# A change to a kernel

A Trainium2 kernel in raw Bass. Each change is traced through the code before it is run; then its result is given, and at the end why.

## The inputs

From the reference program:

~~~python
D_MODEL = 1024
BATCH = 1
SEQ = 1024
DEPTH = 1
DEC_BATCH = 8
DEC_SEQ = 8
PAST_LEN = 1024
PAGE_SIZE = 128
ATT_HEAD_DIM = 64
ATT_GROUPS = ((128, 1), (512, 4), (2048, 16))
N_ATT_GROUPS = 3
ATT_HEADS_PER_GROUP = 4
ATT_HEADS = N_ATT_GROUPS * ATT_HEADS_PER_GROUP
ATT_WIDTH = ATT_HEADS * ATT_HEAD_DIM
ATT_OUT_WIDTH = ATT_HEADS_PER_GROUP * ATT_HEAD_DIM
ATT_BLOCK = 128
ALIBI_MAX_EXP = 8.0
HG_HEADS = 4
HG_DK = 128
HG_DV = 128
HG_KW = HG_HEADS * HG_DK
HG_VW = HG_HEADS * HG_DV
HG_CHUNK = 64
PEER_HEADS = 8
PEER_NKEYS = 128
PEER_EXPERTS = PEER_NKEYS * PEER_NKEYS
PEER_DHALF = 128
PEER_DQ = 2 * PEER_DHALF
PEER_TOPK = 16
PEER_BLOCK = 256
N_MOD = 6
NORM_EPS = 1e-6
IN_SPLITS = (ATT_WIDTH, ATT_WIDTH, ATT_WIDTH, HG_KW, HG_VW, HG_KW, HG_VW, D_MODEL, D_MODEL)
IN_COLS = sum(IN_SPLITS)
kernel_name = "hybrid_dilated_attn_hgrn2_peer_adaln_step"
F32 = jnp.float32
_drawn_inputs = setup_inputs
def setup_inputs(seed: int = 0) -> dict:
    key = jax.random.key(seed)
    ks = jax.random.split(key, 32)
    def nrm(k, shape, scale):
        return jax.random.normal(k, shape, F32) * scale
    def buf_shape(window):
        return (DEPTH, DEC_BATCH, min(window, PAST_LEN), ATT_HEADS_PER_GROUP, ATT_HEAD_DIM)
    D = D_MODEL
    return {
        "x_prompt": nrm(ks[0], (BATCH, SEQ, D), 1.0),
        "x_sample": nrm(ks[1], (DEC_BATCH, DEC_SEQ, D), 1.0),
        "cache_k0": nrm(ks[2], buf_shape(ATT_GROUPS[0][0]), 1.0),
        "cache_v0": nrm(ks[3], buf_shape(ATT_GROUPS[0][0]), 1.0),
        "cache_k1": nrm(ks[4], buf_shape(ATT_GROUPS[1][0]), 1.0),
        "cache_v1": nrm(ks[5], buf_shape(ATT_GROUPS[1][0]), 1.0),
        "cache_k2": nrm(ks[6], buf_shape(ATT_GROUPS[2][0]), 1.0),
        "cache_v2": nrm(ks[7], buf_shape(ATT_GROUPS[2][0]), 1.0),
        "state_hgrn": nrm(ks[8], (DEPTH, DEC_BATCH, HG_HEADS, HG_DK, HG_DV), 0.3),
        "c_prompt": nrm(ks[9], (BATCH, D), 1.0),
        "c_sample": nrm(ks[10], (DEC_BATCH, D), 1.0),
        "ada_w": nrm(ks[11], (DEPTH, D, N_MOD * D), 0.5 * D ** -0.5),
        "ada_b": nrm(ks[12], (DEPTH, N_MOD * D), 0.02),
        "norm1_g": 1.0 + nrm(ks[13], (DEPTH, D), 0.02),
        "w_in": nrm(ks[14], (DEPTH, D, IN_COLS), D ** -0.5),
        "w_att_branch": nrm(ks[15], (DEPTH, ATT_OUT_WIDTH, D), ATT_OUT_WIDTH ** -0.5),
        "w_hg_branch": nrm(ks[16], (DEPTH, HG_VW, D), HG_VW ** -0.5),
        "w_out": nrm(ks[17], (DEPTH, D, D), D ** -0.5),
        "hg_lower_bound": nrm(ks[18], (DEPTH + 1, HG_KW), 0.1),
        "hg_norm_g": 1.0 + nrm(ks[19], (DEPTH, HG_DV), 0.02),
        "norm2_g": 1.0 + nrm(ks[20], (DEPTH, D), 0.02),
        "peer_wq": nrm(ks[21], (DEPTH, D, PEER_HEADS * PEER_DQ), D ** -0.5),
        "peer_subkeys": nrm(ks[22], (DEPTH, PEER_HEADS, 2, PEER_NKEYS, PEER_DHALF), PEER_DHALF ** -0.5),
        "peer_u": nrm(ks[23], (DEPTH, PEER_EXPERTS, D), D ** -0.5),
        "peer_v": nrm(ks[24], (DEPTH, PEER_EXPERTS, D), 0.5),
        "final_norm_g": 1.0 + nrm(ks[25], (D,), 0.02),
    }
def setup_inputs(seed=0):
    import zlib
    import numpy as np
    out = dict(_drawn_inputs(seed))
    spreads = {}
    factors = {'norm1_g': 2.856, 'hg_norm_g': 8.0, 'norm2_g': 17.681, 'final_norm_g': 7.749}
    for name, (base, spread) in spreads.items():
        noise = np.random.default_rng([zlib.crc32(name.encode()), seed]).standard_normal(out[name].shape)
        drawn = base * np.exp(spread * noise) if base else spread * noise
        out[name] = __import__('jax').numpy.asarray(drawn.astype(out[name].dtype))
    for name, factor in factors.items():
        out[name] = (out[name] * factor).astype(out[name].dtype)
    return out
~~~

## The kernel

This version passes the check below. Parts that the changes do not touch are left out, as marked.

~~~python
from contextlib import ExitStack
import numpy as np
import concourse.bass as bass
from concourse import mybir
F32 = mybir.dt.float32
F16 = mybir.dt.float16
U32 = mybir.dt.uint32
ALU = mybir.AluOpType
ACT = mybir.ActivationFunctionType
AX = mybir.AxisListType.X
P = 128
D = 1024
# ... lines 13 to 15 left out
NS = NB * NT
TOK = SEQ + NS
PT = SEQ // P
EPS = 1e-6
GROUPS = ((128, 1), (512, 4), (1024, 16))
HPG, DH = 4, 64
GW = HPG * DH
AW = len(GROUPS) * GW
HH, HK = 4, 128
HW = HH * HK
CH = 32
NCH = P // CH
HEADS, KEYS, TOPK, DHALF = 8, 128, 16, 128
# ... lines 29 to 103 left out
class Ordered:
    def __init__(self, eng, sem):
        self.eng, self.sem, self.base, self.n = eng, sem, 0, 0
    def turn(self, i, steps, start):
        self.base, self.n = i * steps + start, 0
    def __call__(self, ins):
        ins.then_inc(self.sem, 1)
        self.n += 1
        self.eng.wait_ge(self.sem, self.base + self.n)
# ... lines 113 to 117 left out
        for name, (shape, dtype) in SCRATCH.items():
            kind = scratch_kind if isinstance(scratch_kind, str) else scratch_kind(name)
            t[name] = nc.dram_tensor(name, shape, dtype, kind=kind).ap()
    def c(self, name, rows=P):
        a, n = AT[name]
        return self.const[0:rows, a:a + n]
    def sem(self, name):
        handle = self.nc.alloc_semaphore(name=name)
        self.sems.append(handle)
        return handle
# ... lines 128 to 137 left out
        def _(sp):
            sp.dma_start(pr.const[:, :], pr.t["const"]).then_inc(loaded, 16)
            sp.wait_ge(loaded, 16)
SPLIT = 64.0
def first_norm(pr, h_hi, h_lo, c_t):
    nc, t = pr.nc, pr.t
    CW, CHUNKS, RING, TILES, BANKS, TMP = 512, 4, 3, PT + 1, 5, 3
    UNITS = 2 * KD + 1
# ... lines 146 to 149 left out
    x_in = [pr.sem(f"fn_xin{j}") for j in range(PT // 2 + 1)]
# ... lines 151 to 153 left out
        sb = lambda name, shape, dt=F32: cx.enter_context(nc.sbuf_tensor(f"fn_{name}", shape, dt))
# ... lines 155 to 160 left out
        junk = sb("junk", [P, D])
        ssq, mean, log, root, factor, rstd = (sb(n, [P, TILES]) for n in ("ssq", "mean", "log", "root", "factor", "rstd"))
        rows, vecs = sb("rows", [3 * KD, P]), sb("vecs", [P, 3 * KD])
# ... lines 164 to 168 left out
        block = cx.enter_context(nc.Block("first_norm"))
# ... lines 170 to 185 left out
        def _(pool):
            pool.dma_start(rows[0:2 * KD, :], t["ada_b"][0, 0:2 * D].rearrange("(k p) -> k p", p=P)).then_inc(v_in, 16)
            pool.dma_start(rows[2 * KD:3 * KD, :], t["norm1_g"][0].rearrange("(k p) -> k p", p=P)).then_inc(v_in, 16)
# ... lines 189 to 215 left out
                tr = nc.tensor.transpose(p_c[:, k, 0:9], c9[:, k * P:(k + 1) * P], pr.c("ident")[0:9, 0:9])
# ... lines 217 to 326 left out
MOD_IN = 16 * (1 + NB)
def load_modulation(pr, eng, buf, ix, landed):
    cols = slice(ix * D, (ix + 1) * D)
    eng.dma_start(buf[0][:, :], pr.t["mod"][0, cols].partition_broadcast(P)).then_inc(landed, 16)
    for b in range(NB):
        eng.dma_start(buf[1][b * NT:(b + 1) * NT, :], pr.t["mod"][1 + b, cols].partition_broadcast(NT)).then_inc(landed, 16)
# ... lines 333 to 336 left out
    for g, (w, _) in enumerate(GROUPS):
# ... lines 338 to 354 left out
def project_attend(pr, h_hi, h_lo, w_v):
    nc, t = pr.nc, pr.t
    BLK, RING, BLOCKS = 8, 4, 24
    TILES = PT + 1
    CHUNKS, AHEAD_UNITS, EACH = len(NCOLS), 28, 2
# ... lines 360 to 365 left out
    w_in, stored = ([pr.sem(f"pa_{n}{s}") for s in range(2)] for n in ("win", "stored"))
    src = t["proj_n"][0:SEQ, 0:3 * AW].rearrange("s (g j c) -> s j g c", j=3, g=3)
# ... lines 368 to 393 left out
        sb = lambda name, shape, dt=F32: cx.enter_context(nc.sbuf_tensor(f"pa_{name}", shape, dt))
# ... lines 395 to 397 left out
        st = [sb(f"st{s}", [P, TILES, 512]) for s in range(2)]
# ... lines 399 to 412 left out
        block = cx.enter_context(nc.Block("project_attend"))
# ... lines 414 to 478 left out
            def turn(n):
                b = n % RING
                pe.wait_ge(qkv_in[b], landed(n))
                pe.wait_ge(qkt, n + 1)
                for j in range(4):
                    mm = nc.tensor.transpose(ps_tr[:, j, :], qkv[b][:, j // 2, (j % 2) * P:(j % 2 + 1) * P],
                                             pr.c("ident"))
                mm.then_inc(tr, 1)
# ... lines 487 to 655 left out
        def _(pool):
            pool.sem_inc(rec_free, 2)
            for n in range(BLOCKS):
                g, s = n // BLK, n % 2
                pool.wait_ge(o_done, n + 2)
                pool.wait_ge(ml_done, n + 3)
                for a, e, rows in rows_of(t["att_rec"][g, 0:SEQ].rearrange("s (h c) -> s h c", h=HPG), n):
                    pool.dma_start(rows, rec[s][a:e, :, :]).then_inc(rec_stored, 16)
                pool.wait_ge(rec_stored, transfers(n) * 16)
                pool.sem_inc(rec_free, 1)
def mixer(pr):
    nc, t = pr.nc, pr.t
    w_v = t["w_in"][0].rearrange("(k p) n -> p k n", p=P)
    with nc.sbuf_tensor("h_hi1", [P, KD, TOK], F16) as h_hi, nc.sbuf_tensor("h_lo1", [P, KD, TOK], F16) as h_lo, \
            nc.sbuf_tensor("c_t", [P, KD, 9], F32) as c_t:
# ... lines 671 to 678 left out
def attention_merge(pr, c_t):
    nc, t = pr.nc, pr.t
    (top, diff, w_done, den, rden, wn, prod, att, turned, evac, stored, tfree) = (pr.sem(f"am_{n}") for n in (
        "top", "diff", "w", "den", "rden", "wn", "prod", "att", "turned", "evac", "stored", "tfree"))
# ... lines 683 to 688 left out
    CW, FIRST, RING = 512, 2 * D, 4
    CHUNKS = (6 * D - FIRST) // CW
    cond_v = t["ada_w"][0].rearrange("(k p) n -> p k n", p=P)
    with ExitStack() as cx:
        sb = lambda name, shape: [cx.enter_context(nc.sbuf_tensor(f"am_{name}{s}", shape, F32)) for s in range(2)]
# ... lines 694 to 701 left out
        block = cx.enter_context(nc.Block("attention_merge"))
        src = t["att_rec"].rearrange("g t c -> t g c")
        sample = t["sample_rec"].rearrange("g (b h t) c -> g b h t c", h=HPG, t=NT)
        dst = t["att_t"].rearrange("(k p) t -> p k t", p=P)
        def tiles(eng, tile):
            for n in range(PT):
                tile(n, n % 2, n // 2, P)
            tile(PT, 0, PT // 2, NS)
# ... lines 710 to 776 left out
            def tile(n, s, i, rows):
                act.wait_ge(diff, n + 1)
                nc.scalar.activation(w[s][0:rows], w[s][0:rows], ACT.Exp, scale=0.125).then_inc(w_done, 1)
                if n:
                    empty(n - 1, 1 - s, P)
# ... lines 782 to 790 left out
            def tile(n, s, i, rows):
                if n:
                    chunk(n - 1)
                pe.wait_ge(att, n + 1)
                pe.wait_ge(evac, n + 1)
                for k in range(2):
                    tr = nc.tensor.transpose(ps[s][:, k, 0:rows], at[s][0:rows, k * P:(k + 1) * P],
                                             pr.c("ident")[0:rows, 0:rows])
                tr.then_inc(turned, 1)
# ... lines 800 to 812 left out
            def tile(n, s, i, rows):
                if n >= 2:
                    store(n - 2)
                pool.wait_ge(evac, n + 3)
                pool.dma_start(dst[:, :, bass.ds(n * P, rows)], at_t[s][:, :, 0:rows]).then_inc(stored, 16)
                pool.wait_ge(stored, n * 16 + 16)
                pool.sem_inc(tfree, 1)
# ... lines 820 to 824 left out
def attention_sample(pr, h_hi, h_lo, w_v):
    nc, t = pr.nc, pr.t
    loaded, zeroed, new_tr, new_t, stored = (pr.sem(f"as_{n}") for n in ("loaded", "zeroed", "newtr", "newt", "stored"))
# ... lines 828 to 833 left out
    w_hi_done, w_lo_done, filled, emptied = (pr.sem(f"as_{n}") for n in ("whi", "wlo", "filled", "emptied"))
    CHUNKS, UNITS = 2 * HW // P, 3
# ... lines 836 to 838 left out
        sb = lambda name, shape: cx.enter_context(nc.sbuf_tensor(f"as_{name}", shape, F32))
# ... lines 840 to 859 left out
        block = cx.enter_context(nc.Block("attention_sample"))
# ... lines 861 to 952 left out
                        mm = nc.tensor.transpose(ps_pt[:, kb, :], prob[:, kb * P:(kb + 1) * P], pr.c("ident"))
# ... lines 954 to 1057 left out
        def _(pool):
            pool.sem_inc(rec_free, 1)
            with pool.Fori(0, 2) as i:
                for g in range(3):
                    n = i * 3 + g
                    pool.wait_ge(rec_done, n * 3 + 3)
                    pool.dma_start(t["sample_rec"][g, bass.ds(i * P, P)], rec[:, :]).then_inc(stored, 16)
                    pool.wait_ge(stored, n * 16 + 16)
                    pool.sem_inc(rec_free, 1)
def recurrence(pr, h_hi, h_lo, w_v):
# ... lines 1068 to 1078 left out
    w_hi_done, w_lo_done, filled, emptied = (pr.sem(f"hg_{n}") for n in ("whi", "wlo", "filled", "emptied"))
    ZC, UNITS = 2 * P, 5
    with ExitStack() as cx:
        sb = lambda name, shape: cx.enter_context(nc.sbuf_tensor(f"hg_{name}", shape, F32))
# ... lines 1083 to 1102 left out
        block = cx.enter_context(nc.Block("recurrence"))
        state_in = t["state_hgrn"][0].rearrange("b h k v -> k b h v")
        state_out = t["hgrn_s"][0].rearrange("b h k v -> k b h v")
        def tiles(tile, first):
            for n in range(first, PT + 1):
                tile(n, n % 2, *((P, CH, "p") if n < PT else (NS, NT, "s")))
# ... lines 1109 to 1336 left out
        def _(pe):
            def fill(c, u, ks):
# ... lines 1339 to 1345 left out
                for j, a, width, at in spans:
                    cols = slice(j * P, (j + 1) * P)
# ... lines 1348 to 1408 left out
def mixer_merge(pr):
    nc, t = pr.nc, pr.t
    KA, KH = GW // P, HW // P
    acts_in = [pr.sem(f"mm_acts{k}") for k in range(KA + KH)]
    x_hi_done, x_lo_done, w_hi_done, w_lo_done = (pr.sem(f"mm_{n}") for n in ("xhi", "xlo", "whi", "wlo"))
    w_in = [pr.sem(f"mm_win{s}") for s in range(2)]
    z_in = [pr.sem(f"mm_zin{s}") for s in range(2)]
    (prod_a, prod_h, sig, scaled_a, scaled_h, summed, stored, m_free) = (pr.sem(f"mm_{n}") for n in (
        "proda", "prodh", "sig", "scaleda", "scaledh", "summed", "stored", "mfree"))
    with ExitStack() as cx:
        sb = lambda name, shape: cx.enter_context(nc.sbuf_tensor(f"mm_{name}", shape, F32))
# ... lines 1420 to 1426 left out
        ps_a = cx.enter_context(nc.psum_tensor("mm_psa", [P, 3 * 512], F32))
        ps_h = cx.enter_context(nc.psum_tensor("mm_psh", [P, 3 * 512], F32))
        block = cx.enter_context(nc.Block("mixer_merge"))
# ... lines 1430 to 1433 left out
        def _(sp):
            for k in range(KA + KH):
                src = t["att_t"][k * P:(k + 1) * P] if k < KA else t["oh_t"][(k - KA) * P:(k - KA + 1) * P]
# ... lines 1437 to 1501 left out
        def _(pool):
            pool.sem_inc(m_free, 2)
            with pool.Fori(0, turns) as i:
                for s in range(2):
                    n = i * 2 + s
                    pool.wait_ge(summed, n + 1)
                    pool.dma_start(t["mix_t"][bass.ds(n * P, P), :], ma[s][:, 0, :]).then_inc(stored, 16)
                    pool.wait_ge(stored, n * 16 + 16)
                    pool.sem_inc(m_free, 1)
def output_and_norm(pr, h_hi, h_lo):
    nc, t = pr.nc, pr.t
    TILES = PT + 1
    (w_hi_done, w_lo_done, m_hi_done, m_lo_done, gates_in, mod_in, gmod, product, gated, added, stored, o_free, sq, ms, ln, rexp,
     newton, scaled, h_ready, turned, hi_done, lo_done, passed) = (pr.sem(f"mo_{n}") for n in (
         "whi", "wlo", "mhi", "mlo", "gates", "modin", "gmod", "product", "gated", "added", "stored", "ofree", "sq", "ms", "ln",
         "rexp", "newton", "scaled", "hready", "turned", "hidone", "lodone", "passed"))
    w_in = [pr.sem(f"mo_win{k}") for k in range(KD)]
    in_ = [pr.sem(f"mo_in{s}") for s in range(2)]
    with ExitStack() as cx:
        sb = lambda name, shape, dt=F32: cx.enter_context(nc.sbuf_tensor(f"mo_{name}", shape, dt))
        w = [sb(f"w{s}", [P, D]) for s in range(4)]
        w_hi, w_lo = sb("whi", [P, KD, D], F16), sb("wlo", [P, KD, D], F16)
        g1, scl, shf = ([sb(f"{n}{r}", [P, D]) for r in range(2)] for n in ("g", "scl", "shf"))
        gain, junk = sb("gain", [P, D]), sb("junk", [P, D])
# ... lines 1526 to 1528 left out
        ssq, mean, log, root, factor, rstd = (sb(n, [P, TILES]) for n in ("ssq", "mean", "log", "root", "factor", "rstd"))
        ps = [cx.enter_context(nc.psum_tensor(f"mo_ps{s}", [P, D], F32)) for s in range(2)]
        p_t = [cx.enter_context(nc.psum_tensor(f"mo_pt{s}", [P, KD, P], F32)) for s in range(2)]
        block = cx.enter_context(nc.Block("output_and_norm"))
# ... lines 1533 to 1537 left out
        def _(sp):
# ... lines 1539 to 1542 left out
            def load(n):
# ... lines 1544 to 1547 left out
                src = t["x_prompt"][0][n * P:(n + 1) * P, :] if n < PT else x_s
# ... lines 1549 to 1560 left out
        def _(pe):
# ... lines 1562 to 1574 left out
            def turn(n):
                rows, s = rows_of(n), n % 2
                pe.wait_ge(h_ready, n + 1)
                if n >= 2:
                    pe.wait_ge(lo_done, n - 1)
                for k in range(KD):
                    tr = nc.tensor.transpose(p_t[s][:, k, 0:rows], h[s][0:rows, k * P:(k + 1) * P],
                                             pr.c("ident")[0:rows, 0:rows])
                tr.then_inc(turned, 1)
# ... lines 1584 to 1621 left out
        def _(dve):
# ... lines 1623 to 1628 left out
            def residual(n):
                r, s = slice(0, rows_of(n)), n % 2
                dve.wait_ge(product, n + 1)
                if n >= 2:
                    dve.wait_ge(o_free, n - 1)
                nc.vector.scalar_tensor_tensor(o[s][r, :], ps[s][r, :], 1.0 / SPLIT, g1[kind(n)][r, :],
                                               ALU.mult, ALU.mult).then_inc(gated, 1)
                dve.wait_ge(gated, n + 1)
                nc.vector.tensor_tensor(o[s][r, :], o[s][r, :], x[s][r, :], ALU.add).then_inc(added, 1)
            def low_part(n):
                rows = rows_of(n)
                cols = slice(n * P, n * P + rows)
# ... lines 1641 to 1680 left out
        def _(pool):
            pool.wait_ge(mod_in, 16 + 2 * MOD_IN)
            for n in range(TILES):
                r, s = slice(0, rows_of(n)), n % 2
                pool.wait_ge(added, n + 1)
                pool.dma_start(t["x1"][n * P:n * P + rows_of(n), :], o[s][r, :]).then_inc(stored, 16)
                pool.wait_ge(scaled, n + 1)
                pool.sem_inc(passed, 1)
                nc.gpsimd.tensor_tensor(h[s][r, :], h[s][r, :], shf[kind(n)][r, :], ALU.add).then_inc(h_ready, 1)
                pool.wait_ge(stored, n * 16 + 16)
                pool.sem_inc(o_free, 1)
WSCALE = 16.0
def score_weights(pr, wsc_hi, wsc_lo):
# ... lines 1694 to 1699 left out
    with ExitStack() as cx:
        sb = lambda name, shape: cx.enter_context(nc.sbuf_tensor(f"sw_{name}", shape, F32))
# ... lines 1702 to 1707 left out
        block = cx.enter_context(nc.Block("score_weights"))
        wq = t["peer_wq"][0].rearrange("(k p) n -> k p n", p=P)
        def part(buf, k, q):
            return buf[:, bass.ds(k, 1), q * 4 * P:(q + 1) * 4 * P].rearrange("p a n -> p (a n)")
        @block.sync
        def _(sp):
            sp.dma_start(sub[:, :, :], t["peer_subkeys"][0].rearrange("h p k d -> k (h p) d")).then_inc(sub_in, 16)
            load = lambda k, s: sp.dma_start(raw[s][:, :, :].rearrange("p j f -> p (j f)"), wq[k]).then_inc(w_in[s], 16)
            for s in range(2):
                load(s, s)
            for k in range(2, KD):
                sp.wait_ge(turned, (k - 1) * NQ)
                load(k, k % 2)
        @block.tensor
        def _(pe):
# ... lines 1723 to 1727 left out
                    mm = nc.tensor.transpose(ps_s[:, j, :], sub[:, q * 4 + j, :], pr.c("ident"))
# ... lines 1729 to 1731 left out
            def turn(k, s, q):
                pe.wait_ge(wt_done, k * NQ + q + 1)
                for j in range(4):
                    mm = nc.tensor.transpose(ps_t[q % 2][:, j, :], raw[s][:, q * 4 + j, :], pr.c("ident"))
                mm.then_inc(turned, 1)
# ... lines 1737 to 1754 left out
        def _(act):
            for q in range(NQ):
                act.wait_ge(sub_tr, q + 1)
                nc.scalar.copy(sub_tt[:, q * 4:q * 4 + 4, :], ps_s[:, :, :]).then_inc(sub_t, 1)
            act.sem_inc(product, 2)
            with act.Fori(0, KD) as k:
                for q in range(NQ):
                    act.wait_ge(turned, k * NQ + q + 1)
                    act.wait_ge(product, k * NQ + q + 1)
                    nc.scalar.copy(wt[q % 2][:, :, :], ps_t[q % 2][:, :, :]).then_inc(wt_done, 1)
        @block.vector
        def _(dve):
            with dve.Fori(0, KD) as k:
                for q in range(NQ):
                    dve.wait_ge(product, k * NQ + q + 3)
                    nc.vector.tensor_scalar(part(wsc_hi, k, q), ps_o[q % 2][:, :], SPLIT, None, ALU.mult).then_inc(hi_done, 1)
                    dve.wait_ge(hi_done, k * NQ + q + 1)
                    nc.vector.scalar_tensor_tensor(part(wsc_lo, k, q), ps_o[q % 2][:, :], SPLIT, part(wsc_hi, k, q),
                                                   ALU.mult, ALU.subtract).then_inc(lo_done, 1)
def key_scores(pr, h_hi, h_lo, wsc_hi, wsc_lo):
    nc, t = pr.nc, pr.t
    N = 2 * HEADS * KEYS
    product, evacuated, stored = pr.sem("ks_product"), pr.sem("ks_evac"), [pr.sem(f"ks_stored{s}") for s in range(2)]
    with ExitStack() as cx:
        st = [cx.enter_context(nc.sbuf_tensor(f"ks_st{s}", [P, N], F32)) for s in range(2)]
        ps = [cx.enter_context(nc.psum_tensor(f"ks_ps{s}", [P, N], F32)) for s in range(2)]
        block = cx.enter_context(nc.Block("key_scores"))
# ... lines 1782 to 1794 left out
        def _(act):
            for n in range(PT + 1):
                rows, s = (P if n < PT else NS), n % 2
                act.wait_ge(product, n + 1)
                if n >= 2:
                    act.wait_ge(stored[s], n // 2 * 16)
                nc.scalar.activation(st[s][0:rows, :], ps[s][0:rows, :], ACT.Copy, scale=1.0 / SPLIT).then_inc(evacuated, 1)
        @block.sync
        def _(sp):
            for n in range(PT + 1):
                rows, s = (P if n < PT else NS), n % 2
                sp.wait_ge(evacuated, n + 1)
                sp.dma_start(t["scores"][n * P:n * P + rows, :], st[s][0:rows, :]).then_inc(stored[s], 16)
            sp.wait_ge(stored[0], (PT // 2 + 1) * 16)
            sp.wait_ge(stored[1], PT // 2 * 16)
# ... lines 1810 to 1812 left out
AHEAD = SLOTS * PER_SLOT
BT = 8
# ... lines 1815 to 1826 stand in the diff
    u_in, ut_in, g_in, wa_in, wa_stored = two("uin"), two("utin"), two("gin"), two("wain"), two("wastored")
    v_in = two("vin")
    (u_hi_done, u_lo_done, acted, gelu_done, w_done, w_hi_done, w_lo_done, v_sc, v_hi_done, v_lo_done,
     y_done, added, ready, passed) = (pr.sem(f"ex_{n}") for n in (
         "uhi", "ulo", "acted", "gelu", "w", "whi", "wlo", "vsc", "vhi", "vlo", "y", "added", "ready",
         "passed"))
    (sc_in, sc_free, step_s, numbers_in, numbers_out, exp_in, exp_done, routed, picks_tr, pk_step, hot_eq, hot, scattered,
     evac) = (pr.sem(f"rt_{n}") for n in (
         "scin", "scfree", "step", "numin", "numout", "expin", "exp", "routed", "pickstr", "pkstep", "hoteq", "hot",
# ... lines 1836 to 1841 stand in the diff
    rows_of = lambda table, eb: t[table][0].rearrange("(a b) d -> b a d", b=KEYS)[eb]
    rows_in = lambda n: P if n < PT else NS
    SPANS = ((0, 512), (512, SEQ), (SEQ, TOK))
    bank_of = lambda c, s: (s * 2 + c, s * 2 + c, 4)[c] * 512
    with ExitStack() as cx:
        sb = lambda name, shape, dt=F32: cx.enter_context(nc.sbuf_tensor(f"ex_{name}", shape, dt))
        with ExitStack() as early:
# ... lines 1849 to 1866 left out
        acc = sb("acc", [P, PT + 1, D])
        gate = [sb(f"gate{s}", [P, TOK]) for s in range(2)]
        v = [sb(f"v{s}", [P, D]) for s in range(2)]
        with ExitStack() as late:
            sb = lambda name, shape, dt=F32: late.enter_context(nc.sbuf_tensor(f"ex_{name}", shape, dt))
            v_hi, v_lo = ([sb(f"{n}{s}", [P, D], F16) for s in range(2 * EB)] for n in ("vhi", "vlo"))
            w_both = [sb(f"wboth{s}", [P, 2 * TOK], F16) for s in range(2 * EB)]
            u = [sb(f"u{s}", [P, D]) for s in range(2)]
# ... lines 1875 to 1880 stand in the diff
                ps_p = early.enter_context(nc.psum_tensor("rt_psp", [P, 4, P], F32))
            ps_y = [late.enter_context(nc.psum_tensor(f"ex_psy{s}", [P, 512], F32)) for s in range(YB)]
            block = late.enter_context(nc.Block("experts"))
            def run(eng, half):
                half(0, None, 0)
                half(1, 0, 1, True)
                with eng.Fori(1, FIRST // 2) as i:
# ... lines 1888 to 1902 left out
            def _(sp):
# ... lines 1904 to 1906 left out
                def turn(eb, s):
                    sp.wait_ge(u_lo_done, eb + 3)
                    if not (isinstance(eb, int) and eb < 2):
                        sp.wait_ge(acted, eb * 3 + 3)
                    sp.sem_inc(turn_clear, 1)
                    for dst, src in ((ut_h, u_hi), (ut_l, u_lo)):
                        sp.dma_start_transpose(dst[s][:, :, :], src[s][:, :, :].rearrange("p k d -> p (k d)")).then_inc(ut_in[s], 16)
# ... lines 1914 to 1939 left out
                def half(g1, g2, p, kept=False):
                    if g1 is None:
                        return
                    for b in range(EB):
                        n, eb, s = g1 * EB + b, block_at(g1, b, kept), b % 2
                        if kept:
# ... lines 1946 to 1948 left out
                            sp.wait_ge(w_lo_done, n + 1)
                            sp.dma_start(wa[s][:, :], act_all[eb]).then_inc(wa_in[s], 16)
                        else:
                            if more(eb, 2):
                                load_u(eb + 2, s)
                            if more(eb, 1):
                                turn(eb + 1, 1 - s)
                        if isinstance(g1, int) and g1 + b == 0:
# ... lines 1957 to 1959 left out
                        sp.dma_start(gate[s][:, :].rearrange("p (m t) -> p m t", t=RUN), gates[eb]).then_inc(g_in[s], 16)
# ... lines 1961 to 1966 stand in the diff
                def half(g1, g2, p, kept=False):
                    if g1 is None:
                        return
                    for b in range(EB):
                        eb, s, k = g1 * EB + b, b % 2, EB * p + b
                        pool.wait_ge(v_in[s], (eb - s) * 8 + 16)
                        pool.sem_inc(passed, 1)
                        nc.gpsimd.tensor_scalar(v[s][:, :], v[s][:, :], SPLIT, None, ALU.mult).then_inc(v_sc, 1)
                        pool.wait_ge(v_sc, eb + 1)
                        pool.sem_inc(passed, 1)
                        if not (isinstance(g1, int) and g1 < 2):
                            pool.wait_ge(y_done, (g1 - 1) * len(UNITS))
                            pool.sem_inc(passed, 1)
                        nc.gpsimd.tensor_copy(v_hi[k][:, :], v[s][:, :]).then_inc(v_hi_done, 1)
# ... lines 1981 to 1986 stand in the diff
                def split(eb, s):
# ... lines 1988 to 1990 left out
                    nc.scalar.activation(u_hi[s][:, :, :], u[s][:, :].rearrange("p (k d) -> p k d", k=KD), ACT.Copy, scale=SPLIT)\
                        .then_inc(u_hi_done, 1)
                def gelu(eb, s):
                    for c, (a, e) in enumerate(SPANS):
                        act.wait_ge(acted, eb * 3 + c + 7)
                        nc.scalar.activation(wa[s][:, a:e], ps_a[:, bank_of(c, s):bank_of(c, s) + e - a],
                                             ACT.Gelu_apprx_tanh, scale=1.0 / SPLIT).then_inc(gelu_done, 1)
# ... lines 1998 to 2010 left out
                def expand(n):
                    r = rows_in(n)
                    act.wait_ge(numbers_in, n + 1)
                    for e in range(2):
                        src = ixf[0:r].rearrange("p (h e) k -> p e h k", e=2)[:, e]
# ... lines 2016 to 2036 left out
                def half(g1, g2, p, kept=False):
                    for b in range(EB) if g1 is not None else ():
                        n, eb, s, k = g1 * EB + b, block_at(g1, b, kept), b % 2, EB * p + b
                        if not kept:
                            if more(eb, 2):
                                split(eb + 2, s)
                            if isinstance(g1, int) and n < 2:
                                act.wait_ge(wa_stored[s], AHEAD // 2 * 16)
                            act.wait_ge(w_lo_done, n + 1)
                            gelu(eb, s)
                        act.wait_ge(w_done, n + 3)
                        if not (isinstance(g1, int) and g1 < 2):
# ... lines 2049 to 2054 stand in the diff
                step = Ordered(dve, step_s)
                own = Ordered(dve, pk_step)
                STEPS = 23
                V.tensor_copy(iota_h[:, :, :], pr.c("iota128").unsqueeze(2).broadcast_to([P, KEYS, INNER])).then_inc(ready, 1)
                V.tensor_copy(ranks[:, :, :], pr.c("iota16").unsqueeze(2).broadcast_to([P, TOPK, TOPK])).then_inc(ready, 1)
                dve.wait_ge(ready, 2)
                dve.sem_inc(u_lo_done, 2)
                dve.sem_inc(w_done, 2)
                dve.sem_inc(w_lo_done, 2)
                dve.sem_inc(added, YB)
                def split(eb, s):
                    dve.wait_ge(u_hi_done, eb + 1)
                    V.scalar_tensor_tensor(u_lo[s][:, :, :].rearrange("p k d -> p (k d)"), u[s][:, :], SPLIT,
                                           u_hi[s][:, :, :].rearrange("p k d -> p (k d)"), ALU.mult, ALU.subtract)\
                        .then_inc(u_lo_done, 1)
                def picks(n):
# ... lines 2071 to 2073 left out
                    src = lambda c: ps_p[:, c, 0:r].rearrange("p (g t) -> p g t", t=BT)
# ... lines 2075 to 2186 left out
                def half(g1, g2, p, kept=False):
                    for b in range(EB):
                        if g1 is not None:
# ... lines 2190 to 2192 left out
                            else:
                                if more(eb, 2):
                                    split(eb + 2, s)
                                dve.wait_ge(gelu_done, eb * 3 + 9)
                            dve.wait_ge(g_in[s], (at - s) * 8 + 16)
                            V.scalar_tensor_tensor(wa[s][:, :], wa[s][:, :], WSCALE, gate[s][:, :], ALU.mult, ALU.mult).then_inc(w_done, 1)
# ... lines 2199 to 2205 stand in the diff
                            if isinstance(g2, int) and g2 == 0:
# ... lines 2207 to 2213 stand in the diff
                pe.sem_inc(acted, 6)
                def products(eb, s, spans):
                    if spans[0] == 0:
                        pe.wait_ge(ut_in[s], (eb - s) * 16 + 32)
                    for c in spans:
                        a, e = SPANS[c]
                        at = bank_of(c, s)
                        pe.wait_ge(gelu_done, eb * 3 + (c + 1 if c < 2 else 6))
# ... lines 2222 to 2233 left out
                        mm = nc.tensor.transpose(ps_p[:, c, 0:r], src, pr.c("ident")[0:r, 0:r])
                    mm.then_inc(picks_tr, 1)
                def scatter(g):
# ... lines 2237 to 2242 left out
                    for b in range(BT):
                        token = lambda x, c: x[s][:, c, b // INNER, :, b % INNER]
# ... lines 2245 to 2253 stand in the diff
                    else:
                        passes = [(SEQ, v_hi), (SEQ, v_lo)]
                    mms = [(w_both[EB * q + b][:, c:c + P], v_[EB * q + b]) for b in range(EB) for c, v_ in passes]
# ... lines 2257 to 2262 stand in the diff
                    for j in range(PER_SLOT):
                        eb = n * PER_SLOT + j
# ... lines 2265 to 2268 left out
                def half(g1, g2, p, kept=False):
                    for b in range(EB):
                        if g1 is not None and not kept:
                            eb = block_at(g1, b, kept)
                            products(eb, b % 2, (0, 1, 2))
                        if g2 is not None and b == 0:
# ... lines 2275 to 2377 stand in the diff
        output_and_norm(pr, h_hi, h_lo)
        pr.clear_semaphores()
        with nc.sbuf_tensor("wsch", [P, KD, 2 * HEADS * KEYS], F16) as wsc_hi, \
                nc.sbuf_tensor("wscl", [P, KD, 2 * HEADS * KEYS], F16) as wsc_lo:
# ... lines 2382 to 2388 stand in the diff
        pr = Program(nc, t, ctx, scratch_kind)
        load_constants(pr)
        for n, stage in enumerate(STAGES):
            if stages is None or n in stages:
# ... lines 2393 to 2413 left out
    for name, shape in _OUTS:
# ... lines 2415 to 2418 left out
~~~

## The check

Each version is built for the chip and then run in the instruction-level simulator with its race detector on. The run must end, and the outputs must be finite and agree with the reference within bounds. A version can fail by a data race, a semaphore race, a deadlock, NaN or inf, wrong values, a read of memory that it has not written, or a refusal by the build. The simulator fills memory that was never written with NaN and refuses most reads of bytes that still belong to an earlier tile.

## Change 1, to the kernel above

~~~diff
--- before.py
+++ after.py
@@ -1815,12 +1815,16 @@
 INNER = 2
 GROUPS_A = TOK // BT
 PER_TILE = P // BT
-def experts(pr, h_hi, h_lo, finish):
+def experts(pr, h_hi, h_lo):
     nc, t = pr.nc, pr.t
     HP = 2 * HEADS
     NGR, FIRST = KEYS // EB, AHEAD // EB
     UNITS = [(m, a) for m in range(PT + 1) for a in range(2)]
     SHARE = (range(0, 4), range(4, 8), range(8, 13), range(13, 18))
+    LAST_M = [PT] + list(range(PT))
+    LAST_UNITS = [(m, a) for m in LAST_M for a in range(2)]
+    NORM_M = [0, 1, PT] + list(range(2, PT))
+    SETS = ((0, 1), (2, 2), (3, 4), (5, 6), (7, 8))
     YB = 3
     more = lambda eb, n: not isinstance(eb, int) or eb + n < KEYS
     two = lambda name: [pr.sem(f"ex_{name}{s}") for s in range(2)]
@@ -1836,6 +1840,9 @@
          "scattered", "evac"))
     stage_stored = [pr.sem(f"sg_stored{s}") for s in range(2)]
     copied = pr.sem("ex_copied")
+    folded, base_in, xg, x2, x2_end, ssq, ms, ln, rstd, newton, y_ready, stored = (pr.sem(f"on_{n}") for n in (
+        "folded", "base", "xg", "x2", "x2end", "ssq", "ms", "ln", "rstd", "newton", "y", "stored"))
+    x_in = [pr.sem(f"on_in{s}") for s in range(4)]
     turn_clear = pr.sem("ex_turnclear")
     act_all = t["act_all"]
     gates = t["gate_all"].rearrange("m p e t -> e p m t")
@@ -1875,6 +1882,10 @@
             u_hi, u_lo = ([sb(f"{n}{s}", [P, KD, P], F16) for s in range(2)] for n in ("uhi", "ulo"))
             ut_h, ut_l = ([sb(f"{n}{s}", [P, KD, P], F16) for s in range(2)] for n in ("uth", "utl"))
             wa = [sb(f"wa{s}", [P, TOK]) for s in range(2)]
+            st = sb("st", [P, 6, PT + 1])
+            x_at = [u[0][:, :], u[1][:, :], wa[0][:, 0:D], wa[1][:, 0:D]]
+            fg = gate[0][:, 0:D]
+            norm_rows = lambda p: P if NORM_M[p] < PT else NS
             ps_a = late.enter_context(nc.psum_tensor("ex_psa", [P, 5 * 512], F32))
             with ExitStack() as early:
                 ps_g = early.enter_context(nc.psum_tensor("rt_psg", [P, BT, KEYS], F32))
@@ -1961,6 +1972,28 @@
                         sp.wait_ge(v_lo_done, n + 1)
                         sp.dma_start(v[s][:, :], rows_of("peer_v", eb)).then_inc(v_in[s], 16)
                 run(sp, half)
+                def load_x(p):
+                    if p >= 4:
+                        sp.wait_ge(x2, p - 3)
+                    m, r = NORM_M[p], norm_rows(p)
+                    sp.dma_start(x_at[p % 4][0:r, :], t["x1"][m * P:m * P + r, :]).then_inc(x_in[p % 4], 16)
+                def store_y(p):
+                    sp.wait_ge(y_ready, p + 1)
+                    m, r = NORM_M[p], norm_rows(p)
+                    dst = t["y_prompt"][0][m * P:m * P + r, :] if m < PT else t["y_sample"].rearrange("b t d -> (b t) d")
+                    sp.dma_start(dst, acc[0:r, m, :]).then_inc(stored, 16)
+                sp.wait_ge(u_lo_done, KEYS + 2)
+                load_x(0)
+                load_x(1)
+                sp.wait_ge(v_lo_done, KEYS + 2)
+                load_modulation(pr, sp, v, 5, base_in)
+                sp.wait_ge(w_lo_done, KEYS + 2)
+                sp.dma_start(fg, t["final_norm_g"].partition_broadcast(P)).then_inc(base_in, 16)
+                for p in range(2, PT + 1):
+                    load_x(p)
+                for p in range(PT + 1):
+                    store_y(p)
+                sp.wait_ge(stored, (PT + 1) * 16)
             @block.gpsimd
             def _(pool):
                 pool.sem_inc(v_lo_done, 2)
@@ -1981,6 +2014,11 @@
                         pool.wait_ge(v_hi_done, eb + 1)
                         nc.gpsimd.tensor_tensor(v_lo[k][:, :], v[s][:, :], v_hi[k][:, :], ALU.subtract).then_inc(v_lo_done, 1)
                 run(pool, half)
+                for p in range(PT):
+                    part = acc[0:norm_rows(p), NORM_M[p], :]
+                    pool.wait_ge(x_in[p % 4], p // 4 * 16 + 16)
+                    pool.wait_ge(xg, p + 1)
+                    nc.gpsimd.tensor_tensor(part, part, x_at[p % 4][0:norm_rows(p), :], ALU.add).then_inc(x2, 1)
             @block.scalar
             def _(act):
                 act.sem_inc(gelu_done, 6)
@@ -2049,6 +2087,35 @@
                             act.wait_ge(y_done, (g1 - 1) * len(UNITS))
                         nc.scalar.activation(w_both[k][:, 0:TOK], wa[s][:, :], ACT.Copy).then_inc(w_hi_done, 1)
                 run(act, half)
+                def square(p):
+                    r = slice(0, norm_rows(p))
+                    if p < PT:
+                        act.wait_ge(x2, p + 1)
+                    else:
+                        act.wait_ge(x2_end, 1)
+                    nc.scalar.activation(ps_a[r, 2 * 512:2 * 512 + D], acc[r, NORM_M[p], :], ACT.Square,
+                                         accum_out=st[r, 0, p:p + 1]).then_inc(ssq, 1)
+                def root(i):
+                    p, e = SETS[i]
+                    r = slice(0, norm_rows(p))
+                    act.wait_ge(ms, i + 1)
+                    nc.scalar.activation(st[r, 2, p:e + 1], st[r, 1, p:e + 1], ACT.Ln).then_inc(ln, 1)
+                    act.wait_ge(ln, i + 1)
+                    nc.scalar.activation(st[r, 3, p:e + 1], st[r, 2, p:e + 1], ACT.Exp, scale=-0.5).then_inc(rstd, 1)
+                square(0)
+                square(1)
+                root(0)
+                square(2)
+                root(1)
+                square(3)
+                square(4)
+                square(5)
+                root(2)
+                square(6)
+                square(7)
+                root(3)
+                square(8)
+                root(4)
             @block.vector
             def _(dve):
                 V = nc.vector
@@ -2199,7 +2266,7 @@
                             dve.wait_ge(w_hi_done, at + 1)
                             V.tensor_tensor(w_both[k][:, TOK + NS:], wa[s][:, 0:SEQ], w_both[k][:, 0:SEQ], ALU.subtract)
                             V.tensor_tensor(w_both[k][:, TOK:TOK + NS], wa[s][:, SEQ:TOK], w_both[k][:, SEQ:TOK], ALU.subtract).then_inc(w_lo_done, 1)
-                        for n in SHARE[b] if g2 is not None else ():
+                        for n in SHARE[b] if g2 is not None and g1 is not None else ():
                             dve.wait_ge(y_done, g2 * len(UNITS) + n + 1)
                             m, a = UNITS[n]
                             part = acc[:, m, a * 512:(a + 1) * 512]
@@ -2207,7 +2274,73 @@
                                 V.tensor_copy(part, ps_y[n % YB][:, :]).then_inc(added, 1)
                             else:
                                 V.tensor_tensor(part, part, ps_y[n % YB][:, :], ALU.add).then_inc(added, 1)
+                def add_last(i):
+                    for n in (2 * i, 2 * i + 1):
+                        dve.wait_ge(y_done, (NGR - 1) * len(UNITS) + n + 1)
+                        m, a = LAST_UNITS[n]
+                        part = acc[:, m, a * 512:(a + 1) * 512]
+                        V.tensor_tensor(part, part, ps_y[n % YB][:, :], ALU.add).then_inc(added, 1)
+                def residual(p):
+                    m, r = NORM_M[p], slice(0, norm_rows(p))
+                    if m < PT:
+                        dve.wait_ge(added, YB + (NGR - 1) * len(UNITS) + 2 * LAST_M.index(m) + 2)
+                        src = acc[r, m, :]
+                    else:
+                        dve.wait_ge(folded, 1)
+                        src = ps_a[r, 0:D]
+                    V.scalar_tensor_tensor(acc[r, m, :], src, 1.0 / (SPLIT * WSCALE), v[0 if m < PT else 1][r, :],
+                                           ALU.mult, ALU.mult).then_inc(xg, 1)
+                def mean(i):
+                    p, e = SETS[i]
+                    r = slice(0, norm_rows(p))
+                    dve.wait_ge(ssq, e + 1)
+                    V.tensor_scalar(st[r, 1, p:e + 1], st[r, 0, p:e + 1], 1.0 / D, EPS, ALU.mult, ALU.add).then_inc(ms, 1)
+                def scale(i):
+                    p, e = SETS[i]
+                    r, cols = slice(0, norm_rows(p)), slice(p, e + 1)
+                    dve.wait_ge(rstd, i + 1)
+                    newton_step = Ordered(dve, newton)
+                    newton_step.turn(i, 4, 0)
+                    newton_step(V.tensor_tensor(st[r, 4, cols], st[r, 3, cols], st[r, 1, cols], ALU.mult))
+                    newton_step(V.tensor_tensor(st[r, 4, cols], st[r, 4, cols], st[r, 3, cols], ALU.mult))
+                    newton_step(V.tensor_scalar(st[r, 4, cols], st[r, 4, cols], -0.5, 1.5, ALU.mult, ALU.add))
+                    newton_step(V.tensor_tensor(st[r, 5, cols], st[r, 3, cols], st[r, 4, cols], ALU.mult))
+                    for q in range(p, e + 1):
+                        part = acc[r, NORM_M[q], :]
+                        V.scalar_tensor_tensor(part, part, st[r, 5, q:q + 1], fg[r, :], ALU.mult, ALU.mult).then_inc(y_ready, 1)
                 run(dve, half)
+                add_last(0)
+                add_last(1)
+                dve.wait_ge(base_in, 16 + MOD_IN)
+                residual(0)
+                add_last(2)
+                residual(1)
+                residual(2)
+                add_last(3)
+                residual(3)
+                mean(0)
+                add_last(4)
+                residual(4)
+                mean(1)
+                scale(0)
+                add_last(5)
+                residual(5)
+                scale(1)
+                add_last(6)
+                residual(6)
+                mean(2)
+                add_last(7)
+                residual(7)
+                mean(3)
+                scale(2)
+                add_last(8)
+                residual(8)
+                dve.wait_ge(xg, PT + 1)
+                dve.wait_ge(x_in[0], PT // 4 * 16 + 16)
+                V.tensor_tensor(acc[:, PT - 1, :], acc[:, PT - 1, :], x_at[0][:, :], ALU.add).then_inc(x2_end, 1)
+                scale(3)
+                mean(4)
+                scale(4)
             @block.tensor
             def _(pe):
                 pe.wait_ge(ready, 2)
@@ -2245,9 +2378,9 @@
                         nc.tensor.matmul(ps_g[:, b, :], token(hot_e, 0), token(hot_g, 0), start=True, stop=False)
                         mm = nc.tensor.matmul(ps_g[:, b, :], token(hot_e, 0), token(hot_g, 1), start=False, stop=True)
                     mm.then_inc(scattered, 1)
-                def unit(g2, n, q):
+                def unit(g2, n, q, units):
                     pe.wait_ge(added, g2 * len(UNITS) + n + 1)
-                    m, a = UNITS[n]
+                    m, a = units[n]
                     if m < PT:
                         rows = m * P
                         passes = [(rows, v_hi), (rows, v_lo), (TOK + NS + rows, v_hi)]
@@ -2257,6 +2390,14 @@
                     for j, (w, v_) in enumerate(mms):
                         mm = nc.tensor.matmul(ps_y[n % YB][:, :], w, v_[:, a * 512:(a + 1) * 512], start=(j == 0), stop=(j == len(mms) - 1))
                     mm.then_inc(y_done, 1)
+                def fold():
+                    pe.wait_ge(added, YB + (NGR - 1) * len(UNITS) + 2)
+                    pe.wait_ge(gelu_done, KEYS * 3 + 6)
+                    for a in range(0, D, 512):
+                        for e in range(2):
+                            mm = nc.tensor.matmul(ps_a[0:NS, a:a + 512], pr.c("ident")[:, e * NS:(e + 1) * NS],
+                                                  acc[:, PT, a:a + 512], start=(e == 0), stop=(e == 1))
+                    mm.then_inc(folded, 1)
                 for n in range(SLOTS):
                     if n:
                         turn_picks(n - 1)
@@ -2275,103 +2416,10 @@
                             pe.wait_ge(w_lo_done, (g2 + 1) * EB + 2)
                             pe.wait_ge(v_lo_done, (g2 + 1) * EB + 2)
                         for n in SHARE[b] if g2 is not None else ():
-                            unit(g2, n, 1 - p)
+                            unit(g2, n, 1 - p, UNITS if g1 is not None else LAST_UNITS)
+                            if g1 is None and n == 5:
+                                fold()
                 run(pe, half)
-        finish(acc)
-def output_norm(pr, acc):
-    nc, t = pr.nc, pr.t
-    folded = pr.sem("on_folded")
-    base_in, xg, x2, ssq, ms, ln, rstd, newton, y_ready, stored, o_free = (pr.sem(f"on_{n}") for n in (
-        "base", "xg", "x2", "ssq", "ms", "ln", "rstd", "newton", "y", "stored", "ofree"))
-    x_in = [pr.sem(f"on_in{s}") for s in range(2)]
-    with ExitStack() as cx:
-        sb = lambda name, shape: cx.enter_context(nc.sbuf_tensor(f"on_{name}", shape, F32))
-        x = [sb(f"x{s}", [P, D]) for s in range(2)]
-        y = [sb(f"y{s}", [P, D]) for s in range(2)]
-        o = [sb(f"o{s}", [P, D]) for s in range(2)]
-        st = [sb(f"st{s}", [P, 8]) for s in range(2)]
-        g2, fg, junk = [sb(f"g2{s}", [P, D]) for s in range(2)], sb("fg", [P, D]), sb("junk", [P, D])
-        ps_x = cx.enter_context(nc.psum_tensor("on_psx", [P, D], F32))
-        block = cx.enter_context(nc.Block("output_norm"))
-        def tiles(eng, *steps):
-            with eng.Fori(0, PT // 2) as i:
-                for step in steps:
-                    for s in range(2):
-                        step(i * 2 + s, s, i, P)
-            for step in steps:
-                step(PT, 0, PT // 2, NS)
-        @block.sync
-        def _(sp):
-            load_modulation(pr, sp, g2, 5, base_in)
-            sp.dma_start(fg[:, :], t["final_norm_g"].partition_broadcast(P)).then_inc(base_in, 16)
-            def tile(n, s, i, rows):
-                sp.wait_ge(x2, n + 1)
-                sp.dma_start(x[s][0:rows, :], t["x1"][bass.ds(n * P, rows), :]).then_inc(x_in[s], 16)
-            tiles(sp, tile)
-        @block.tensor
-        def _(pe):
-            for a in range(0, D, 512):
-                for e in range(2):
-                    mm = nc.tensor.matmul(ps_x[0:NS, a:a + 512], pr.c("ident")[:, e * NS:(e + 1) * NS], acc[:, PT, a:a + 512],
-                                          start=(e == 0), stop=(e == 1))
-            mm.then_inc(folded, 1)
-        @block.vector
-        def _(dve):
-            V = nc.vector
-            dve.sem_inc(x2, 2)
-            dve.wait_ge(base_in, 16 + MOD_IN)
-            def residual(n, s, i, rows):
-                r = slice(0, rows)
-                dve.wait_ge(x_in[s], i * 16 + 16)
-                if rows == P:
-                    part = acc[:, bass.ds(n, 1), :].rearrange("p a d -> p (a d)")
-                else:
-                    dve.wait_ge(folded, 1)
-                    part = ps_x[r, :]
-                V.scalar_tensor_tensor(y[s][r, :], part, 1.0 / (SPLIT * WSCALE), g2[0 if rows == P else 1][r, :],
-                                       ALU.mult, ALU.mult).then_inc(xg, 1)
-                dve.wait_ge(xg, n + 1)
-                V.tensor_tensor(y[s][r, :], y[s][r, :], x[s][r, :], ALU.add).then_inc(x2, 1)
-            def mean(n, s, i, rows):
-                r = slice(0, rows)
-                dve.wait_ge(ssq, n + 1)
-                V.tensor_scalar(st[s][r, 1:2], st[s][r, 0:1], 1.0 / D, EPS, ALU.mult, ALU.add).then_inc(ms, 1)
-            def scale(n, s, i, rows):
-                r = slice(0, rows)
-                dve.wait_ge(rstd, n + 1)
-                step = Ordered(dve, newton)
-                step.turn(n, 3, 0)
-                step(V.scalar_tensor_tensor(st[s][r, 4:5], st[s][r, 3:4], st[s][r, 1:2], st[s][r, 3:4], ALU.mult, ALU.mult))
-                step(V.tensor_scalar(st[s][r, 4:5], st[s][r, 4:5], -0.5, 1.5, ALU.mult, ALU.add))
-                step(V.tensor_tensor(st[s][r, 5:6], st[s][r, 3:4], st[s][r, 4:5], ALU.mult))
-                dve.wait_ge(o_free, n + 1)
-                V.scalar_tensor_tensor(o[s][r, :], y[s][r, :], st[s][r, 5:6], fg[r, :], ALU.mult, ALU.mult).then_inc(y_ready, 1)
-            tiles(dve, residual, mean, scale)
-        @block.scalar
-        def _(act):
-            def squares(n, s, i, rows):
-                r = slice(0, rows)
-                act.wait_ge(x2, n + 3)
-                nc.scalar.activation(junk[r, :], y[s][r, :], ACT.Square, accum_out=st[s][r, 0:1]).then_inc(ssq, 1)
-                act.wait_ge(ssq, n + 1)
-            def root(n, s, i, rows):
-                r = slice(0, rows)
-                act.wait_ge(ms, n + 1)
-                nc.scalar.activation(st[s][r, 2:3], st[s][r, 1:2], ACT.Ln).then_inc(ln, 1)
-                act.wait_ge(ln, n + 1)
-                nc.scalar.activation(st[s][r, 3:4], st[s][r, 2:3], ACT.Exp, scale=-0.5).then_inc(rstd, 1)
-            tiles(act, squares, root)
-        @block.gpsimd
-        def _(pool):
-            pool.sem_inc(o_free, 2)
-            def tile(n, s, i, rows):
-                pool.wait_ge(y_ready, n + 1)
-                whole = t["y_prompt"][0] if rows == P else t["y_sample"].rearrange("b t d -> (b t) d")
-                dst = whole[bass.ds(n * P, P), :] if rows == P else whole
-                pool.dma_start(dst, o[s][0:rows, :]).then_inc(stored, 16)
-                pool.wait_ge(stored, n * 16 + 16)
-                pool.sem_inc(o_free, 1)
-            tiles(pool, tile)
 def peer(pr):
     nc, t = pr.nc, pr.t
     with nc.sbuf_tensor("h_hi", [P, KD, TOK], F16) as h_hi, nc.sbuf_tensor("h_lo", [P, KD, TOK], F16) as h_lo:
@@ -2382,7 +2430,7 @@
             score_weights(pr, wsc_hi, wsc_lo)
             key_scores(pr, h_hi, h_lo, wsc_hi, wsc_lo)
         pr.clear_semaphores()
-        experts(pr, h_hi, h_lo, lambda acc: output_norm(pr, acc))
+        experts(pr, h_hi, h_lo)
 STAGES = (mixer, mixer_merge, peer)
 def build(nc, t, scratch_kind="Internal", stages=None):
     with ExitStack() as ctx:
~~~

### Trace

1. Hunks in order.
 - Header: `finish` goes. `LAST_M`, `LAST_UNITS`, `NORM_M`, `SETS` appear.
 - Semaphores: twelve `on_*` and four `x_in` inside `experts`.
 - Buffers: `st` [P,6,9]; `x_at` aliases `u[0]`, `u[1]`, `wa[0]`, `wa[1]`; `fg` aliases `gate[0]`.
 - SP tail: x1 loads, modulation into `v`, `fg`, and output stores.
 - Pool tail: adds x into `acc`, incrementing `x2`.
 - ACT tail: `square` writes `ps_a` columns 1024..2047 (banks 2, 3); `root` works in `st`.
 - DVE: the last group's adds leave `half`; `add_last`, `residual`, `mean`, `scale` follow `run`.
 - PE: `unit` takes a unit list; `fold` writes `ps_a` banks 0, 1.
 - `output_norm` and its block are removed; the caller drops the lambda.

2. Constants. PT = 8, NS = 64, TOK = 1088, KEYS = 128, and `UNITS` has 18 entries. `SHARE` has four ranges indexed by b, so EB = 4 and NGR = 32. The last group is 31, with base 31*18 = 558. `LAST_M` = 8,0,1,...,7. `NORM_M` = 0,1,8,2,...,7.

3. Are the aliased buffers free when SP loads them? `u_lo_done` begins at 2 and gains 128, so `sp.wait_ge(u_lo_done, KEYS + 2)` is the last split, which itself followed `u_hi`. `v_lo_done` at 130 follows Pool's last read of `v`. `w_lo_done` at 130 follows the last read of `wa`, and the `gate` read came earlier in that chain. Those waits stand before the respective loads, except that `load_x(0)` and `load_x(1)` need only `u`. All three are free.

4. Modulation count: `load_modulation` gives 16*(1+8) = 144 on `base_in`, and `fg` gives 16. DVE waits for 160, the whole total. Nine row loads and the `fg` load share the semaphore, but only the full count is waited on. This closes.

5. The x ring. `load_x(4)` waits `x2` >= 1, `load_x(8)` waits `x2` >= 5. Pool p = 4 waits `x_in[0]` >= 32. DVE at the end waits `x_in[0]` >= 48, after loads 0, 4, 8. Each slot has only one load in flight. Pool makes 8 increments of `x2`; the ninth tile uses `x2_end`. Closed.

6. Does the tail deadlock? DVE runs `add_last(0)`, `add_last(1)`, needing y_done up to 562. Unit 3 needs `added` >= 562, which is 3 + 559 adds, so the last group's first add suffices. `residual(0)` waits 3+558+2*1+2 = 565, exactly the adds of n = 0..3. `residual(2)` waits `folded`; `fold` comes after unit 5 and needs `added` >= 563 and `gelu_done` >= 390 = 6+384, both reachable. `mean(0)` needs `ssq` 2: residuals 0, 1 and Pool's two adds precede it. `mean(1)` needs 3; ACT has run `root(0)` then `square(2)`. `mean(2)` needs 5; residual(4) came before. `mean(3)` needs 7; residual(6) came before, and `root(2)` has `ms` >= 3. `square(7)` has residual(7). `mean(4)` needs 9; `square(8)` waits `x2_end`, raised before `scale(3)`. No cycle.

7. PSUM. `fold` and `residual(2)` use banks 0 and 1 of `ps_a`; ACT `square` uses banks 2 and 3. `ps_y` is separate. `fold` waits for all gelu reads. No bank is shared by two engines at once. The operands are legal: Pool touches only SBUF, and DVE takes at most one PSUM input.

8. In-place normalisation: `scale` overwrites `acc` after `rstd`, which follows `ms`, which follows `ssq`. So square's read and Pool's write are ordered first. `newton` advances 4 per set, matching `turn(i, 4, 0)`. `SETS` gives tile p = 2 (64 rows) its own set. The stores wait `y_ready` >= p+1, in DVE order. Closed.

9. Does reordering the last group preserve the order of accumulations into `acc`? The question concerns `V.tensor_tensor(part, part, ps_y[n % YB][:, :], ALU.add)` in `add_last`, which reads `part` written in group 30. In the ordinary order a part recurs 18 adds later. With PT first, `acc[:, 8, 0:512]` is written by group 30 at n = 16 and read by the last group at n = 0, only two adds later.
 Number adds from 0. Group 30 starts at 540, so n = 16 is add 556 and n = 17 is add 557. `added` equals 3 plus completed adds, so completion of 556 is `added` = 560 and of 557 is 561.

10. Which wait orders them? `dve.wait_ge(y_done, (NGR - 1) * len(UNITS) + n + 1)` is y_done >= 559 for n = 0. The PE's unit 0 waits `pe.wait_ge(added, g2 * len(UNITS) + n + 1)`, that is `added` >= 559, proving 556 adds complete, numbers 0..555. Add 556 is not among them. For n = 1, y_done >= 560 follows `added` >= 560, proving adds through 556, while the needed one is 557. Each is short by exactly one.

11. Does another wait cover it? In the half with g1 = 31, `w_lo_done` is raised before the b = 3 adds 13..17, so the PE's waits on `w_lo_done` and `v_lo_done` say nothing about adds 16 and 17. The last half is skipped on DVE by `if g2 is not None and g1 is not None`, adding no wait on `added`. `add_last` never waits `added`; the first such wait, 565, is in `residual(0)`, too late. So both the read and the write of `acc[:, 8, :]` follow an earlier DVE write with no completion wait.

12. Does DVE program order suffice? The Trainium skill's VectorE page says the drain does not make a same-engine read-after-write safe and that a semaphore is needed. It also measured one intervening DVE op as removing the stale read; here one add intervenes in each case. On silicon the value may therefore come out right, but a detector that follows waits sees an unordered pair. The kernel itself waits on its own engine in `Ordered`, in `dve.wait_ge(gated, n + 1)`, and in the new `dve.wait_ge(added, ...)` of `residual`. The pair exists on every schedule.

13. Remaining place: `square(0)` and `square(1)` both write `ps_a` banks 2 and 3 as a dump, and squares 3, 4, 5 do likewise. The removed code had `act.wait_ge(ssq, n + 1)` after each. Now only `x2` is waited, which does not depend on the previous square. This is a same-engine write after write of a discarded result; the ScalarE queue is FIFO, and whether a detector objects is less sure. It would also be a data race.

14. Space: `st` adds 6*9*4 = 216 bytes per partition. Much of the live total stands in left-out lines, so it cannot be formed; growth is small.

15. Ranking: the unordered read of `acc[:, 8, :]` in step 10 is met first, at the first add after `run`. The square dump comes later, with the same class. Counts, aliases and progress otherwise close. The forecast is a data race, with doubt only over whether one intervening DVE op is accepted as order.

Verdict before the run: it fails with a data race (chance of passing: 24 in 100).

### Result

The version failed with a data race.

~~~text
RaceCondition: Single-core race (core 0)
READ(ex_acc) without proper synchronization with prior op WRITE(ex_acc) which is DVE instruction #3691, but this READ is only synchronized with DVE instructions through #3690.
Prior Instruction I-19533 : DVE TensorTensor wait:S[ex_y]>=557 out=[dt.float32@ex_acc_set+8192:[[9216, 128], [1, 512]]] in=[dt.float32@ex_acc_set+8192:[[9216, 128], [1, 512]], dt.float32@ex_psy1_set:[[512, 128], [1, 512]]] op=AluOpType.add  update:S[ex_added]++1
Current Instruction I-19537 : DVE TensorTensor wait:S[ex_y]>=559 out=[dt.float32@ex_acc_set+8192:[[9216, 128], [1, 512]]] in=[dt.float32@ex_acc_set+8192:[[9216, 128], [1, 512]], dt.float32@ex_psy0_set:[[512, 128], [1, 512]]] op=AluOpType.add  update:S[ex_added]++1
~~~

## Trying a fix

Steps 9 to 11 found it: I-19533, with `S[ex_y]>=557`, is add 556; I-19537, with `>=559`, is `add_last(0)` at n = 0, ordered only through #3690. A wait on `added` for 561 covers n = 0 and 1. Step 13's uncounted `square` dump needs `ssq`.

~~~diff
--- before.py
+++ after.py
@@ -2089,4 +2089,6 @@
                 run(act, half)
                 def square(p):
+                    if p:
+                        act.wait_ge(ssq, p)
                     r = slice(0, norm_rows(p))
                     if p < PT:
@@ -2310,4 +2312,5 @@
                         V.scalar_tensor_tensor(part, part, st[r, 5, q:q + 1], fg[r, :], ALU.mult, ALU.mult).then_inc(y_ready, 1)
                 run(dve, half)
+                dve.wait_ge(added, YB + (NGR - 1) * len(UNITS))
                 add_last(0)
                 add_last(1)
~~~

The value 3 + 558 = 561 is reached by adds already ahead in the DVE queue, so the wait completes both group 30 writes of `acc[:, 8, :]` without a cycle. Each square then waits only for earlier squares, whose count on `ssq` is exactly p. No buffer or increment is added. The remaining risk is a later fault in the new tail, whose aliases and left-out lines have not yet run to the end. Chance of passing: 80 in 100.

The patched version passed the check.

The run confirms the patch as a whole; neither wait was tested alone, and the patched version was not run on a chip. The `added` wait cures the reported race; at n = 0 it gives up overlap with add 557, since 560 would do. The `ssq` waits are already implied for squares 2, 3, 6 and 8. "Each square then waits only for earlier squares" is false: each also waits on `x2` or `x2_end`.

## Why change 1 failed

The deciding rule is the checker's: off TensorE, an access to bytes that the same engine wrote needs an explicit drain or a wait that proves that write complete, directly or through another engine's wait; queue order is not enough. Before the change a slice recurred 18 adds later, so the PE's wait on `added` covered it. The Trainium skill's VectorE page asks for a semaphore too, yet measured that one intervening DVE op removes the stale read. So this pair is likely harmless on a chip; not run.

The trace in hindsight. The forecast before the run was right, by the true cause. Steps 9 to 11 decided it. The result settles step 15's doubt: the checker does not accept one intervening DVE op as order.

Step 13 is false in "Now only `x2` is waited": square(8) waits `x2_end`, and `root(0)` and `root(1)` wait on `ms`, which orders squares 2 and 3 behind their predecessors. Its list is also short: the unordered pairs of neighbouring squares are 0-1, 3-4, 4-5 and 6-7. The patched version has no such gap: `act.wait_ge(ssq, p)` orders each square after the last. Whether the detector would have reported it alone is not run.

To carry over. When a change reorders one pass of an in-place accumulation, recompute how many instructions separate two updates of the same slice, and compare that with the completion count that the existing waits prove at the seam between the old and new order.
